# A change to a kernel

A Trainium2 kernel in Tile. Each change is traced through the code before it is run; then its result is given, and at the end why.

## The inputs

From the reference program:

~~~python
D_MODEL = 1024
BATCH = 1
SEQ = 512
DEPTH = 2
DEC_BATCH = 8
DEC_SEQ = 1
PAST_LEN = 1024
PAGE_SIZE = 128
ATT_HEADS = 8
ATT_KV_HEADS = 2
HEAD_DIM = 64
WINDOW = 128
ATT_BLOCK = 128
M_INNER = D_MODEL // 2
M_HEADDIM = 64
M_HEADS = M_INNER // M_HEADDIM
M_GROUPS = 2
M_STATE = 64
CONV_W = 4
CONV_DIM = M_INNER + 2 * M_GROUPS * M_STATE
M_CHUNK = 128
HG_WIDTH = D_MODEL // 2
HG_HEADS = 4
HG_DK = HG_WIDTH // HG_HEADS
HG_DV = HG_WIDTH // HG_HEADS
HG_CHUNK = 64
D_FF = 2816
N_BRANCH = 3
ALPHA = (2.0 * DEPTH) ** 0.25
BETA = (8.0 * DEPTH) ** -0.25
LN_EPS = 1e-5
RMS_EPS = 1e-6
COL_SPLITS = (ATT_HEADS * HEAD_DIM, ATT_KV_HEADS * HEAD_DIM, ATT_KV_HEADS * HEAD_DIM,
              M_INNER, CONV_DIM, M_HEADS,
              HG_WIDTH, HG_WIDTH, HG_WIDTH, HG_WIDTH,
              N_BRANCH * D_MODEL)
N_IN = sum(COL_SPLITS)
kernel_name = 'hybrid_swa_ssd_hgrn2_deepnorm_step'
~~~

The reference program's inputs, by name, type and shape:

~~~text
x_prompt: float32 [1, 512, 1024]
x_sample: float32 [8, 1, 1024]
cache_swa_k: float32 [2, 8, 128, 2, 64]
cache_swa_v: float32 [2, 8, 128, 2, 64]
state_conv: float32 [2, 8, 3, 768]
state_ssm: float32 [2, 8, 8, 64, 64]
state_hgrn: float32 [2, 8, 4, 128, 128]
ln1_g: float32 [2, 1024]
ln1_b: float32 [2, 1024]
ffn1_wg: float32 [2, 1024, 2816]
ffn1_wu: float32 [2, 1024, 2816]
ffn1_wd: float32 [2, 2816, 1024]
w_in: float32 [2, 1024, 7176]
b_in: float32 [2, 7176]
att_sinks: float32 [2, 8]
conv_w: float32 [2, 4, 768]
conv_b: float32 [2, 768]
dt_bias: float32 [2, 8]
a_log: float32 [2, 8]
d_skip: float32 [2, 8]
ssm_norm_w: float32 [2, 512]
hg_lb_logits: float32 [2, 512]
hg_norm_w: float32 [2, 128]
w_br_att: float32 [2, 512, 1024]
w_br_ssm: float32 [2, 512, 1024]
w_br_hg: float32 [2, 512, 1024]
w_out: float32 [2, 1024, 1024]
ln2_g: float32 [2, 1024]
ln2_b: float32 [2, 1024]
ffn2_wg: float32 [2, 1024, 2816]
ffn2_wu: float32 [2, 1024, 2816]
ffn2_wd: float32 [2, 2816, 1024]
ln3_g: float32 [2, 1024]
ln3_b: float32 [2, 1024]
~~~

## The kernel

This version passes the check below. Parts that the changes do not touch are left out, as marked.

~~~python
import itertools
import math
from contextlib import ExitStack
import numpy as np
import concourse.bass as bass
import concourse.tile as tile
from concourse import mybir
from concourse.masks import make_identity
F32 = mybir.dt.float32
F32R = mybir.dt.float32r
I32 = mybir.dt.int32
U8 = mybir.dt.uint8
AF = mybir.ActivationFunctionType
ALU = mybir.AluOpType
PSUM = bass.MemoryType.PSUM
P = 128
NL = 2
NT = 520
TA = 260
TP = 512
HALVES = ((0, TA), (TA, NT))
DT = 8
NFT = 22
ALPHA = (2.0 * NL) ** 0.25
LN_EPS = 1e-5
RMS_EPS = 1e-6
MH = 8
HGH = 4
CVS = 515
CVW = CVS + 32
NPAR = 194
ONCE = {"s_f", "s_k", "s_q", "s_i", "s_sg", "s_z", "s_aq", "s_ak", "s_av", "s_y", "s_o", "s_x", "kvn", "bc8", "srd", "ahm", "ssc", "spt", "spn", "spe", "spd", "spz", "spy", "spq", "dx", "sdt", "sde", "spd8", "r8", "scv", "pcv", "acc", "dec", "e4", "dta", "dt"}
FFN_GROUPS = ((0, 6), (6, 8), (14, 8))
BANKS = {"g": 4, "s": 3, "x": 1}
EARLY = (6000, 5000, 4000, 3000)
HEAD = 4
HK = DT // 2
HG_ROUNDS = (0, 2, 4, 5)
AT_ROUNDS = (0, 0, 3, 3)
HG_SAMPLES = (5, 6, 8, 10)
class Weights:
    def __init__(self, tc, pool, ahead):
        self.tc, self.nc, self.pool, self.ahead = tc, tc.nc, pool, ahead
        self.units, self.tiles, self.at = [], [], 0
    def add(self, ap, kt, cols):
        self.units.append((ap, kt, cols))
    def add_pair(self, ap0, ap1):
        self.units.append((ap0, ap1))
    def _raw(self):
        return self.pool.tile([P, 1024], F32, tag="ws", name="ws", bufs=5)
    def _split(self, s, n=1024):
        nc = self.nc
        tag, bufs = ("", 5) if n > 512 else ("2", 1)
        h, lo = (
            self.pool.tile([P, 1024 if n > 512 else 512], F32R, tag=t + tag, name=t, bufs=bufs) for t in ("wh", "wl")
        )
        nc.scalar.copy(h[:, :n], s[:, :n])
        nc.vector.tensor_tensor(lo[:, :n], s[:, :n], h[:, :n].bitcast(F32), op=ALU.subtract)
        return h, lo
    def _emit(self):
        nc = self.nc
        unit = self.units[len(self.tiles)]
        with self.tc.high_priority(offset=EARLY[0]):
            if len(unit) == 2:
                self.tiles.append(self._emit_pair(*unit))
                return
# ... lines 67 to 70 left out
            h, lo = (self.pool.tile([P, 1024], F32R, tag=t, name=t, bufs=5) for t in ("wh", "wl"))
# ... lines 72 to 86 left out
        half = lambda t, k: tuple(x[:, k * 512 : k * 512 + 512] for x in t)
# ... lines 88 to 91 left out
    def fill(self, more=0):
        while len(self.tiles) < min(self.at + 1 + self.ahead + more, len(self.units)):
            self._emit()
    def get(self):
        self.fill()
        t = self.tiles[self.at]
        self.tiles[self.at] = None
        self.at += 1
        return t
class Kernel:
    def __init__(self, ctx, tc, aps, dbg=None):
        self.ctx, self.tc, self.nc, self.ap, self.dbg = ctx, tc, tc.nc, aps, dbg or {}
        pool = lambda name, bufs=1, **kw: ctx.enter_context(tc.tile_pool(name=name, bufs=bufs, **kw))
        self.cst = pool("cst")
        self.sums = pool("sums")
        self.act = pool("act")
        self.wp = pool("wp")
        self.tmp = pool("tmp")
        self.ps = pool("ps", space=PSUM)
        self.small = pool("small")
        self.dram = pool("dram", space=bass.MemoryType.DRAM)
        self.w = Weights(tc, self.wp, 2)
        self.open_ln = None
    NACT, NOUT = 14, 14
    NHT = 9
    def slot(self, dt=F32, name="a", cols=NT):
        return self.act.tile([P, CVW], dt, tag="act", name=name, bufs=self.NACT)[:, :cols]
    def out_slot(self, dt=F32, name="o"):
        return self.act.tile([P, NT], dt, tag="out", name=name, bufs=self.NOUT)
    def sum_slot(self, name="s"):
        return self.sums.tile([P, NT], F32, tag="sum", name=name, bufs=DT)
    def sample_slot(self, dt=F32, name="smp", cols=TP):
        return self.sums.tile([P, NT], dt, tag="smp", name=name, bufs=6)[:, :cols]
    def half_tile(self):
        return self.tmp.tile([P, NT - TA], F32, tag="ht", name="ht", bufs=self.NHT)
    def early(self, k):
        return self.tc.high_priority(offset=EARLY[k])
    def bank(self, tag="g"):
        bufs = BANKS[tag]
        return self.ps.tile([P, 512], F32, tag=tag, name=tag, bufs=bufs)
    def gemm(self, ps, wt, xs, half, k0=0, kn=None, first=True, last=True, m=P):
        nc = self.nc
        h, lo, kt, cols = wt
        kn = kn or kt
        c0, c1 = HALVES[half]
        out = ps[:m, : c1 - c0]
        for k in range(kn):
            wc = slice((k0 + k) * cols, (k0 + k) * cols + m)
            xh, xl = xs[k]
            st, en = first and k == 0, last and k == kn - 1
            nc.tensor.matmul(out, lhsT=h[:, wc], rhs=xh[:, c0:c1], start=st, stop=False)
            nc.tensor.matmul(out, lhsT=h[:, wc], rhs=xl[:, c0:c1], start=False, stop=False)
            nc.tensor.matmul(out, lhsT=lo[:, wc], rhs=xh[:, c0:c1], start=False, stop=en)
    def ln_begin(self, half):
        self.s1 = {**getattr(self, "s1", {}), half: self.half_tile()}
        self.s2 = {**getattr(self, "s2", {}), half: self.half_tile()}
    def ln_add(self, half, seen, end=False):
        nc = self.nc
        c0, c1 = HALVES[half]
# ... lines 151 to 162 left out
        if not end:
            nc.gpsimd.tensor_tensor(s2, s2, sq, op=ALU.add)
    def ln_rest(self):
        if self.open_ln:
            self.open_ln()
        self.open_ln = None
    def ln_end(self, half, g, b, split=True, out=None):
        nc = self.nc
        c0, c1 = HALVES[half]
        w = c1 - c0
        with ExitStack() as ahead:
            if half == 0 or not split:
                ahead.enter_context(self.early(2))
            p1, p2, end = self.ln_sums(half, w, split)
        with self.early(2):
            self.ln_apply(half, w, p1, p2, g, b, split, out)
    def ln_sums(self, half, w, split):
        nc = self.nc
        p1, p2 = self.bank("s"), self.bank("s")
        end = half == 1 and not split
        sums = [(p1, self.s1[half], True), (p2, self.s2[half], not end)]
        for p, s, stop in sums[::-1] if end else sums:
            mm = nc.tensor.matmul(p[:, :w], lhsT=self.inv_d, rhs=s[:, :w], start=True, stop=stop)
            if half == 1 and split:
                self.tc.keep_in_program_order(mm)
        if end:
            nc.tensor.matmul(p2[:, :w], lhsT=self.inv_d, rhs=self.sq, start=False, stop=True)
        return p1, p2, end
    def ln_apply(self, half, w, p1, p2, g, b, split, out):
        nc = self.nc
        c0, c1 = HALVES[half]
# ... lines 194 to 198 left out
        nc.scalar.activation(rb, rb, AF.Exp, scale=-0.5)
# ... lines 200 to 211 left out
    def rsqrt(self, r, v):
        nc = self.nc
        a = self.sm(v.shape[1], f"newton{v.shape[1]}")
        nc.vector.tensor_scalar(r.bitcast(I32), v.bitcast(I32), 1, None, op0=ALU.logical_shift_right)
        nc.vector.tensor_scalar(r.bitcast(I32), r.bitcast(I32), -1, 0x5F3759DF, op0=ALU.mult, op1=ALU.add)
        for _ in range(3):
            nc.vector.tensor_tensor(a, r, r, op=ALU.mult)
            nc.vector.scalar_tensor_tensor(a, a, -0.5, v, op0=ALU.mult, op1=ALU.mult)
            nc.vector.scalar_tensor_tensor(r, a, 1.5, r, op0=ALU.add, op1=ALU.mult)
    def residual(self, n, half, p):
        nc = self.nc
        c0, c1 = HALVES[half]
        xh, xl = (t[:, c0:c1].bitcast(F32) for t in self.xs[n])
        y = self.y[n][:, c0:c1]
        nc.vector.scalar_tensor_tensor(y, xl, ALPHA, p[:, : c1 - c0], op0=ALU.mult, op1=ALU.add)
        nc.vector.scalar_tensor_tensor(y, xh, ALPHA, y, op0=ALU.mult, op1=ALU.add)
    def wide(self, name):
        return [self.sum_slot(name) for _ in range(DT)]
    def new_y(self):
        self.y = self.wide("y")
    def ffn_units(self, l, f):
        for j0, n in FFN_GROUPS:
            head = self.halves_head() if j0 == 0 else []
            for j, _, new in head:
                for k in (0, 1) if new else ():
                    self.w.add(self.ap["w_gu"][l, f, j0 + j, k], DT, P)
            for j in range(HEAD if j0 == 0 else 0, n):
                self.w.add_pair(self.ap["w_gu"][l, f, j0 + j, 0], self.ap["w_gu"][l, f, j0 + j, 1])
            for m, _, new in self.halves_last() if j0 + n == NFT else [(m, 0, True) for m in range(DT)]:
                if new:
                    self.w.add(self.ap["w_dn"][l, f, m, :, j0 * P : (j0 + n) * P], n, P)
    @staticmethod
    def there_and_back(tiles, held):
        tiles = list(tiles)
        return [(t, 0, True) for t in tiles] + [(t, 1, k >= held) for k, t in enumerate(tiles[::-1])]
    def halves_head(self):
        return self.there_and_back(range(HEAD), 1)
    def halves_last(self):
        return self.there_and_back(range(DT), 2)
    def ffn(self, l, f, g, b, last=False, then=None):
        nc = self.nc
        sx = None
        for j0, n in FFN_GROUPS:
            hid = [(self.out_slot(F32R, "hh"), self.slot(F32R, "hl")) for _ in range(n)]
            def hidden(j, half, s, up):
                c0, c1 = HALVES[half]
                h, (hh, hl) = s, hid[j]
                nc.vector.scalar_tensor_tensor(h, up, 0.5, s, op0=ALU.mult, op1=ALU.mult)
                nc.scalar.copy(hh[:, c0:c1], h)
                nc.vector.tensor_tensor(hl[:, c0:c1], h, hh[:, c0:c1].bitcast(F32), op=ALU.subtract)
# ... lines 262 to 282 left out
            def down(m, wt, half):
                c0, c1 = HALVES[half]
                w = c1 - c0
                p = self.bank()
                self.gemm(p, wt, hid, half)
                y = self.y[m][:, c0:c1]
                with self.early(1):
                    if j0 == 0:
                        self.residual(m, half, p)
                    else:
                        nc.vector.tensor_tensor(y, y, p[:, :w], op=ALU.add)
# ... lines 294 to 301 left out
    def combine(self):
        nc = self.nc
        raw, b, bd = self.raw
        slots = [self.sample_slot(F32R, "sx", NT) for _ in range(6)] + [self.out_slot(F32R, "sx") for _ in range(5)]
# ... lines 306 to 330 left out
        for n, k0, half in (("11", 0, 0), ("12", HK, 0), ("22", HK, 1)):
            c0, c1 = HALVES[half]
            sx[n] = [tuple(t[:, c0:c1] for t in self.xs[k0 + k]) for k in range(HK)]
        return sx
    def product(self, ps, w, xs, first=False):
        nc = self.nc
        h, lo = w
        out = ps[:, :TA]
        for k, (xh, xl) in enumerate(xs):
            wc = slice(k * P, (k + 1) * P)
            go = {"skip_group_check": not first}
            nc.tensor.matmul(out, lhsT=h[:, wc], rhs=xh, start=first and k == 0, stop=False, **go)
            nc.tensor.matmul(out, lhsT=h[:, wc], rhs=xl, start=False, stop=False, **go)
            nc.tensor.matmul(out, lhsT=lo[:, wc], rhs=xh, start=False, stop=k == HK - 1, **go)
    def gate_up(self, tiles, sx, hidden):
        nc = self.nc
        def begin():
            w, a, m1 = self.w.get(), self.bank(), self.half_tile()
            self.product(a, w["11"], sx["11"], first=True)
            with self.early(1):
                nc.scalar.copy(m1, a[:, :TA])
            return w, a, m1
        todo = list(tiles)
        at = begin()
        for n, j in enumerate(todo):
# ... lines 356 to 377 left out
            with self.early(1):
                nc.vector.tensor_tensor(u2, r[:, :TA], u2, op=ALU.subtract)
                hidden(j, 0, s0, u2)
    def ln_tail(self, step, g, b, bd, last=False):
        self.ln_begin(0)
        self.ln_begin(1)
        held, seen = {}, {0: [], 1: []}
        for m, half, new in self.halves_last():
# ... lines 386 to 388 left out
            seen[half].append(m)
            end = len(seen[half]) == DT
            with self.early(2):
                self.ln_add(half, seen[half], last and half == 1 and end)
            if end:
                rest = lambda half=half: self.ln_end(half, g, b, split=not last, out=self.ap["y"] if last else None)
                if half == 0 or last:
                    rest()
                else:
                    self.open_ln = rest
        y = self.y
        self.raw = (lambda n, half: y[n][:, slice(*HALVES[half])]), b, bd
    def mixer_units(self, l):
        w, ap = self.w, self.ap
        def win(*us):
            for u in us:
                w.add(ap["w_in"][l, u], DT, P)
        def branch(r):
            for n in range(DT):
                win(32 + 8 * r + n)
                if n % 2 == 0:
                    w.add(ap["w_br"][l, r, n // 2], DT, P)
        win(*self.MIX_HEAD, *self.MIX_HEAD)
        win(*[u for u in range(16) if u not in self.MIX_HEAD])
        win(16, 17, 18, 19, 20, 21)
        branch(0)
        w.add(ap["w_dt"][l], DT, MH)
        win(*range(22, 32))
        branch(1)
        branch(2)
        for m, _, new in self.halves_last():
            if new:
                w.add(ap["w_out"][l, m], DT, P)
    MIX_HEAD = (0, 1, 2, 3, 4, 5, 6, 7, 8, 9)
    def sm(self, cols, name, dt=F32, rows=P):
        bufs = 1 if name in ONCE else 2
        return self.small.tile([rows, cols], dt, tag=name, name=name, bufs=bufs)
    def lin(self, evac, m=P, halves=(0, 1)):
        wt = self.w.get()
        for half in halves:
            c0, c1 = HALVES[half]
            p = self.bank()
            self.gemm(p, wt, self.xs, half, m=m)
            with self.early(1):
                evac(p[:m, : c1 - c0], c0, c1)
    def lin_bias(self, out, bias, scale=1.0, halves=(0, 1)):
        self.lin(lambda p, c0, c1: self.nc.scalar.activation(out[:, c0:c1], p, AF.Identity, bias=bias, scale=scale), halves=halves)
    def lin_silu(self, out, hbias, halves=(0, 1)):
        nc = self.nc
        def evac(p, c0, c1):
            u = self.half_tile()[:, : c1 - c0]
            t = self.half_tile()[:, : c1 - c0]
            nc.scalar.activation(u, p, AF.Identity, bias=hbias, scale=0.5)
            nc.scalar.activation(t, p, AF.Tanh, bias=hbias, scale=0.5)
            nc.vector.scalar_tensor_tensor(out[:, c0:c1], t, 1.0, u, op0=ALU.add, op1=ALU.mult)
        self.lin(evac, halves=halves)
    def split(self, y, name, slot=None):
        nc = self.nc
        yh, yl = ((slot or self.out_slot)(F32R, name + x) for x in "hl")
        nc.scalar.copy(yh[:, :TP], y[:, :TP])
        nc.vector.tensor_tensor(yl[:, :TP], y[:, :TP], yh[:, :TP].bitcast(F32), op=ALU.subtract)
        return yh, yl
    def split_samples(self, y8, tiles):
        nc = self.nc
        for j, (yh, yl) in enumerate(tiles):
            y = y8[:, 8 * j : 8 * j + 8]
            nc.scalar.copy(yh[:, TP:], y)
            nc.vector.tensor_tensor(yl[:, TP:], y, yh[:, TP:].bitcast(F32), op=ALU.subtract)
    def rms_rstd(self, sq, inv):
        nc = self.nc
        n = sq.shape[1]
        r = self.slot(name="rst", cols=n)
        p = self.bank("s")
        nc.tensor.matmul(p[:, :n], lhsT=inv, rhs=sq, start=True, stop=True)
        nc.scalar.activation(r, p[:, :n], AF.Ln, bias=self.rms_eps)
        nc.scalar.activation(r, r, AF.Exp, scale=-0.5)
        return r
    def mixer(self, l):
        self.hg_out, self.ms_out, self.at_out, self.mgs = [], [], [], []
        self.sp = {n: self.sm(32, "s_" + n) for n in ("f", "k", "q", "i", "sg", "z", "aq", "ak", "av", "y", "o")}
        self.sp["x"] = self.sm(48, "s_x")
        self.scv, self.pcv = self.sm(144, "scv"), self.sm(18, "pcv")
        self.nc.sync.dma_start(self.scv.rearrange("p (j b w) -> p j b w", b=8, w=3), self.ap["sconv"][l])
        lins = self.hgrn_lin(l)
        st = next(lins)
        aq = {}
        lins = itertools.chain(lins, self.attention_lin(l, aq))
        head = lambda h: self.hgrn_head(l, h, st)
        smp = lambda h: self.hgrn_sample(l, h, st)
        pair = lambda i: self.attention_pair(l, i, aq)
        starts = [(r, head(h)) for h, r in enumerate(HG_ROUNDS)] + [(r, smp(h)) for h, r in enumerate(HG_SAMPLES)]
        self.weave(lins, starts, 22 - len(self.MIX_HEAD), 2)
        with self.early(3):
            self.hgrn_sample_out(l)
        self.mg = self.wide("mg")
        self.weave(self.merge(l, 0, self.hg_out), [(r, pair(i)) for i, r in enumerate(AT_ROUNDS)], DT, 2)
        with self.early(3):
            self.attention_sample(l)
        self.mamba(l)
        self.weave(self.merge(l, 1, self.at_out), [], DT, 0)
        self.split_samples(self.sp["y"], self.ms_out)
        self.weave(self.merge(l, 2, self.ms_out), [], DT, 0)
        self.mix_out(l)
    def weave(self, fill, starts, rounds, pace):
        live = []
        for r in itertools.count():
            if r < rounds:
                next(fill)
            elif not live:
                break
            live += [g for k, g in starts if k == r]
            with self.early(3):
                for _ in range(pace):
                    for g in list(live):
                        if next(g, self) is self:
                            live.remove(g)
    def hgrn_lin(self, l):
        nc = self.nc
        pr, dp, sp = self.par[l], self.dp[l], self.sp
        T = [self.slot(name="hT") for _ in range(HGH)]
        q, it, sg = {}, {}, {}
        def unit(u, halves=(0, 1)):
            hb = dp[:, u : u + 1]
            if u < 4:
                self.lin_bias(T[u], pr[:, 48 + u : 49 + u], halves=halves)
                return
            h, kind = (u - 4) // 3, (u - 4) % 3
            d, n = ((q, "hq"), (it, "hi"), (sg, "hsg"))[kind]
            if h not in d:
                d[h] = self.slot(name=n)
            if kind == 1:
                self.lin_bias(d[h], pr[:, 48 + u : 49 + u], halves=halves)
            else:
                self.lin_silu(d[h], hb, halves)
        for half in (0, 1):
            for u in self.MIX_HEAD:
                unit(u, (half,))
                if half == 0 and u == 2:
                    self.ln_rest()
        yield T, q, it, sg
        for u in range(16):
            if u in self.MIX_HEAD:
                continue
            unit(u)
            yield
    def hgrn_head(self, l, h, st):
        nc, pr = self.nc, self.par[l]
        sp = self.sp
        T, q, it, sg = st
        om, lb = (self.hgc[l][:, k * 4 + h : k * 4 + h + 1] for k in range(2))
        ks, f, sl = self.sum_slot("hk"), T[h][:, :TP], slice(8 * h, 8 * h + 8)
        nc.scalar.activation(ks, T[h], AF.Sigmoid, scale=-1.0)
        nc.scalar.activation(T[h], T[h], AF.Sigmoid)
        nc.vector.tensor_scalar(T[h], T[h], om, lb, op0=ALU.mult, op1=ALU.add)
        nc.vector.tensor_copy(sp["f"][:, sl], T[h][:, TP:])
        nc.vector.tensor_scalar(f, f, math.exp(-20.0), None, op0=ALU.max)
        nc.vector.tensor_scalar(ks, ks, om, None, op0=ALU.mult)
        nc.vector.tensor_copy(sp["k"][:, sl], ks[:, TP:])
        f = f.rearrange("p (b e) -> p b e", e=8)
        v, rv = (self.sum_slot(x)[:, :TP].rearrange("p (b e) -> p b e", e=8) for x in ("hv", "hrv"))
# ... lines 549 to 552 left out
        for a, b in ((2, 1), (6, 7), (3, 2), (5, 6), (4, 5)):
            nc.gpsimd.tensor_tensor(rv[:, :, a], f[:, :, b], rv[:, :, b], op=ALU.mult)
        yield
        qp, ks = self.sum_slot("hep")[:, :TP], ks[:, :TP]
        ep3, em3, q3 = (t[:, :TP].rearrange("p (b e) -> p b e", e=8) for t in (qp, ks, q[h]))
        for out, src, lo, hi in ((ep3, q3, rv, v), (em3, em3, v, rv)):
            nc.vector.tensor_tensor(out[:, :, 0:3], src[:, :, 0:3], lo[:, :, 1:4], op=ALU.mult)
            nc.vector.tensor_tensor(out[:, :, 4:8], src[:, :, 4:8], hi[:, :, 4:8], op=ALU.mult)
        nc.scalar.copy(ep3[:, :, 3], q3[:, :, 3])
        tf, ts = self.sm(64, "tf"), self.sm(64, "ts")
        nc.scalar.copy(tf, v[:, :, 0])
        nc.scalar.copy(ts, v[:, :, 7])
        att = self.att[h % 2]
        tw = self.sm(64, "tw8")
        nc.vector.tensor_tensor(tw, tf, ts, op=ALU.mult)
        def level(i):
            p, w = self.bank("s"), 4 << i
            m = 64 if i == 4 else P
            n = 64 if i else P
            odd = lambda t: t.rearrange("p (b two w) -> p b two w", two=2, w=w)[:, :, 1] if i else t
            for c in range(4):
                out = p[:m, c * n : c * n + n]
                nc.tensor.matmul(
                    out.rearrange("p (b w) -> p b w", w=w) if i else out,
                    lhsT=ks[:, c * P : c * P + m], rhs=odd(qp[:, c * P : (c + 1) * P]), start=True, stop=True,
                )
            if i == 4:
                nc.scalar.copy(att[:64, :, 64:], p[:64, :256].rearrange("p (c t) -> p c t", c=4))
                return
            mask = odd(self.hgmask[:, i * P : (i + 1) * P]).unsqueeze(1)
            if i:
                nb = 64 // w
                nc.vector.copy_predicated(
                    att.rearrange("p c (b two w) -> p c b two w", two=2, w=w)[:, :, :, 1], mask.to_broadcast([P, 4, nb, w]),
                    p[:, :256].rearrange("p (c b w) -> p c b w", c=4, w=w),
                )
            else:
                nc.vector.copy_predicated(att, mask.to_broadcast([P, 4, P]), p.rearrange("p (c t) -> p c t", c=4))
        yield
        level(0)
        nc.vector.tensor_tensor(ep3, ep3, tf.unsqueeze(2).to_broadcast([P, 64, 8]), op=ALU.mult)
        nc.vector.tensor_tensor(em3, em3, ts.unsqueeze(2).to_broadcast([P, 64, 8]), op=ALU.mult)
        w = 8
        for i in range(1, 5):
            level(i)
            nb = TP // (2 * w)
            t2 = tw.rearrange("p (b two) -> p b two", two=2)
            q4, k4 = (t.rearrange("p (b two w) -> p b two w", two=2, w=w) for t in (qp, ks))
            nc.vector.tensor_tensor(q4[:, :, 1], q4[:, :, 1], t2[:, :, 0:1].to_broadcast([P, nb, w]), op=ALU.mult)
            nc.vector.tensor_tensor(k4[:, :, 0], k4[:, :, 0], t2[:, :, 1:2].to_broadcast([P, nb, w]), op=ALU.mult)
            tn = self.sm(nb, f"tw{2 * w}")
            nc.vector.tensor_tensor(tn, t2[:, :, 0], t2[:, :, 1], op=ALU.mult)
            tw, w = tn, 2 * w
            yield
        itok, ktok = self.sum_slot("hit"), self.sum_slot("hkt")
        for src, dst in ((it[h], itok), (ks, ktok)):
            p = self.bank("s")
            for c in range(4):
                cs = slice(c * P, (c + 1) * P)
                nc.tensor.transpose(p[:, cs], src[:, cs], self.ident)
            nc.scalar.copy(dst[:, :TP], p)
        yield
        st = self.sum_slot("hst")
        pst = self.bank("s")
        for c in range(4):
            cs = slice(c * P, (c + 1) * P)
            nc.tensor.matmul(pst[:, cs], lhsT=ktok[:, cs], rhs=itok[:, cs], start=True, stop=True)
        nc.vector.tensor_copy(st[:, :P], pst[:, :P])
        for c in range(1, 4):
            cs, ps = slice(c * P, (c + 1) * P), slice((c - 1) * P, c * P)
            nc.vector.scalar_tensor_tensor(st[:, cs], st[:, ps], tw[:, c : c + 1], pst[:, cs], op0=ALU.mult, op1=ALU.add)
        nc.sync.dma_start(self.ap["o_phg"][l, h], st[:, 3 * P : 4 * P])
        yield
        po = self.bank("s")
        for c in range(4):
            cs = slice(c * P, (c + 1) * P)
            nc.tensor.matmul(po[:, cs], lhsT=att[:, c, :], rhs=itok[:, cs], start=c == 0, stop=False)
        for c in range(1, 4):
            cs, ps = slice(c * P, (c + 1) * P), slice((c - 1) * P, c * P)
            nc.tensor.matmul(po[:, cs], lhsT=qp[:, cs], rhs=st[:, ps], start=False, stop=c == 3)
        o = self.sum_slot("ho")[:, :TP]
        ss, r4 = self.sm(4, "hss"), self.sm(4, "hr4")
        for c in range(4):
            cs = slice(c * P, (c + 1) * P)
            nc.scalar.activation(o[:, cs], po[:, cs], AF.Square, accum_out=ss[:, c : c + 1])
        nc.vector.tensor_scalar(ss, ss, 1.0 / P, RMS_EPS, op0=ALU.mult, op1=ALU.add)
        self.rsqrt(r4, ss)
        nc.vector.tensor_tensor(
            o.rearrange("p (c v) -> p c v", c=4), po.rearrange("p (c v) -> p c v", c=4), r4.unsqueeze(2).to_broadcast([P, 4, P]),
            op=ALU.mult,
        )
        yield
        pt = self.bank("s")
        for c in range(4):
            cs = slice(c * P, (c + 1) * P)
            nc.tensor.transpose(pt[:, cs], o[:, cs], self.ident)
        yv = self.sum_slot("hy")[:, :TP]
        nc.vector.scalar_tensor_tensor(yv, pt, pr[:, 140:141], sg[h][:, :TP], op0=ALU.mult, op1=ALU.mult)
        self.hg_out.append(self.split(yv, "yh"))
        yield
    def hgrn_sample(self, l, h, st):
        nc, sp = self.nc, self.sp
        sl = slice(8 * h, 8 * h + 8)
        for n, t in zip(("q", "i", "sg"), st[1:]):
            nc.vector.tensor_copy(sp[n][:, sl], t[h][:, TP:])
        p = self.bank("x")
        for k, n in enumerate(("f", "k", "q")):
            nc.tensor.transpose(p[:8, k * P : (k + 1) * P], sp[n][:, sl], self.ident)
        r8 = self.sm(3 * P, "r8", rows=8)
        nc.scalar.copy(r8, p[:8, : 3 * P])
        scr = self.dram.tile([8, 3 * P], F32, tag="r8d", name="r8d", bufs=2)
        nc.sync.dma_start(scr, r8)
        for b0 in (0, 4):
            s0 = self.sample_slot()
            s3, fb, kb, qb = (t.rearrange("p (b k) -> p b k", k=P) for t in (s0, *[self.sample_slot() for _ in range(3)]))
            nc.sync.dma_start(s3, self.ap["hgr"][l, h][:, b0 : b0 + 4])
            for k, t in enumerate((fb, kb, qb)):
                nc.sync.dma_start(t, scr[b0 : b0 + 4, k * P : (k + 1) * P].unsqueeze(0).to_broadcast([P, 4, P]))
            nc.gpsimd.tensor_tensor(s3, s3, fb, op=ALU.mult)
            for b in range(4):
                c = 8 * h + b0 + b
                nc.vector.scalar_tensor_tensor(s3[:, b], kb[:, b], sp["i"][:, c : c + 1], s3[:, b], op0=ALU.mult, op1=ALU.add)
            nc.sync.dma_start(self.ap["o_shg"][l, h][:, b0 : b0 + 4], s3)
            yield
            nc.gpsimd.tensor_tensor(qb, qb, s3, op=ALU.mult)
            for b in range(4):
                c = 8 * h + b0 + b
                nc.scalar.activation(kb[:, b], qb[:, b], AF.Copy, accum_out=sp["o"][:, c : c + 1])
    def hgrn_sample_out(self, l):
        nc, sp, pr = self.nc, self.sp, self.par[l]
        o, sq = sp["o"], self.sm(32, "ssq")
        nc.scalar.activation(sq, o, AF.Square)
        p = self.bank("x")
        nc.tensor.matmul(p[:, :32], lhsT=self.inv_hg, rhs=sq, start=True, stop=True)
        nc.vector.tensor_scalar(sq, p[:, :32], RMS_EPS, None, op0=ALU.add)
        r = self.sm(32, "sr32")
        self.rsqrt(r, sq)
        nc.vector.tensor_tensor(o, o, r, op=ALU.mult)
        nc.vector.scalar_tensor_tensor(o, o, pr[:, 140:141], sp["sg"], op0=ALU.mult, op1=ALU.mult)
        self.split_samples(o, self.hg_out)
    def mamba_conv(self, l, j):
        nc = self.nc
        pr, dp = self.par[l], self.dp[l]
# ... lines 696 to 698 left out
        st = self.scv.rearrange("p (j b w) -> p j b w", b=8, w=3)[:, j]
        nc.gpsimd.tensor_copy(sb[:, :, 0:3], st)
        bias = pr[:, 48 + 22 + j : 48 + 23 + j]
        def evac(p, c0, c1):
            if c0 == 0:
                nc.scalar.activation(cb[:, 3 : 3 + TA], p, AF.Identity, bias=bias)
            else:
                nc.scalar.activation(cb[:, 3 + TA : 3 + TP], p[:, : TP - TA], AF.Identity, bias=bias)
                nc.scalar.activation(sb[:, :, 3], p[:, TP - TA :], AF.Identity, bias=bias)
# ... lines 708 to 724 left out
    def mamba_dt(self, l, dr):
# ... lines 726 to 759 left out
        scr = self.dram.tile([32, P], F32, tag="ahd", name="ahd", bufs=2)
        nc.sync.dma_start(scr, ahm)
        yield dt, dta, acc, dec, e4, scr
    def mamba(self, l):
        nc = self.nc
        pr, dp = self.par[l], self.dp[l]
        dr = self.slot(name="mdr")
        self.lin(lambda p, c0, c1: nc.scalar.activation(dr[:MH, c0:c1], p, AF.Identity, bias=self.dtb[l]), m=MH)
        xa, steps, parts = [], self.mamba_dt(l, dr), None
        for j in range(6):
# ... lines 770 to 775 left out
        dt, dta, acc, dec, e4, scr = parts
        z = [self.slot(name="mz") for _ in range(4)]
        for j in range(4):
            self.lin_silu(z[j], dp[:, 28 + j : 29 + j])
            nc.vector.tensor_copy(self.sp["z"][:, 8 * j : 8 * j + 8], z[j][:, TP:])
        self.mamba_sample(l, dt, dta)
        self.by_group(cm)
        y = [self.slot(name="my", cols=TP) for _ in range(4)]
        state = None
        for c in range(4):
            cs = slice(c * P, (c + 1) * P)
            ab = []
            for g in (0, 1):
# ... lines 789 to 795 left out
            for j in range(4):
                nc.tensor.transpose(px[:, j * P : (j + 1) * P], xa[j][:, cs], self.ident)
            xdt, xw = self.slot(name="mxd"), self.slot(name="mxw")
            hp = lambda t: t[:, :TP].rearrange("p (h q) -> p h q", q=64)
            hb = lambda t: t[:, c * 8 : c * 8 + 8].unsqueeze(2).to_broadcast([P, 8, 64])
            nc.vector.tensor_tensor(hp(xdt), hp(px), hb(dt), op=ALU.mult)
            nc.gpsimd.tensor_tensor(hp(xw), hp(xdt), hb(dec), op=ALU.mult)
            pb = self.bank("s")
            nc.tensor.transpose(pb[:, :P], bm[:, cs], self.ident)
# ... lines 805 to 877 left out
        nc.scalar.activation(e, e, AF.Exp, scale=-1.0)
# ... lines 879 to 890 left out
    def mamba_sample(self, l, dt, dta):
        nc, sp = self.nc, self.sp
        pr = self.par[l]
# ... lines 894 to 913 left out
        scr = self.dram.tile([8, 256], F32, tag="bcd", name="bcd", bufs=2)
# ... lines 915 to 945 left out
        p = self.bank("x")
        nc.tensor.matmul(p[:, :8], lhsT=self.inv_ms, rhs=s1, start=True, stop=True)
        nc.vector.tensor_scalar(s1, p[:, :8], RMS_EPS, None, op0=ALU.add)
        r = self.sm(8, "sr8")
        self.rsqrt(r, s1)
        for j in range(4):
            sl = slice(8 * j, 8 * j + 8)
            nc.vector.scalar_tensor_tensor(y[:, sl], y[:, sl], pr[:, 136 + j : 137 + j], r, op0=ALU.mult, op1=ALU.mult)
    def attention_lin(self, l, aq):
        nc = self.nc
        pr = self.par[l]
        k = self.slot(name="ak")
        self.lin_bias(k, pr[:, 48 + 16 : 48 + 17])
        nc.vector.tensor_copy(self.sp["ak"][:, :8], k[:, TP:])
        nc.sync.dma_start(self.ap["o_pk"][l], k[:, TP - P : TP])
        yield
        v = self.slot(name="av")
        self.lin_bias(v, pr[:, 48 + 17 : 48 + 18])
        nc.vector.tensor_copy(self.sp["av"][:, :8], v[:, TP:])
        nc.sync.dma_start(self.ap["o_pv"][l], v[:, TP - P : TP])
        aq["k"], aq["v"] = k, v
        yield
        for i in range(4):
            q = self.slot(name="aq")
            self.lin_bias(q, self.qb[l][:, i : i + 1], scale=0.125)
            nc.vector.tensor_copy(self.sp["aq"][:, 8 * i : 8 * i + 8], q[:, TP:])
            aq[i] = q
            yield
    def by_group(self, t):
        nc = self.nc
        self.grp = [a.rearrange("p c t -> p (c t)") for a in self.att]
        for g in (0, 1):
            rows, other = slice(64 * g, 64 * g + 64), slice(64 - 64 * g, 128 - 64 * g)
            nc.gpsimd.memset(self.grp[g][other], 0.0)
            nc.scalar.copy(self.grp[g][rows], t[rows, :TP])
    def restore_heads(self):
        for t in self.att:
            self.nc.gpsimd.memset(t, 0.0)
    def attention_pair(self, l, i, aq):
        nc = self.nc
        q, k = aq[i], aq["k"]
        if i == 0:
            vt, v = self.slot(name="avt"), aq["v"]
            p = self.bank("s")
            for n in range(4):
                ns = slice(n * P, (n + 1) * P)
                nc.tensor.transpose(p[:, ns], v[:, ns], self.ident)
            nc.scalar.copy(vt[:, :TP], p)
            aq["vt"] = vt
            self.by_group(k)
        vt = aq["vt"]
        bias = self.slot(name="abias", cols=TP)
        nc.sync.dma_start(bias, self.ap["c_abias"][:, i * TP : (i + 1) * TP])
        sink = self.par[l][:, 161 + 8 * i : 169 + 8 * i]
        sc = [self.sample_slot() if i % 2 else self.slot(name="asc", cols=TP) for _ in range(4)]
        m, ng, den, es = (self.sm(8, x) for x in ("am", "ang", "aden", "aes"))
        def part(n, g):
            w = 2 * P if n else P
            return sc[n][:, 2 * P * g : 2 * P * g + w], w
# ... lines 1005 to 1036 left out
        pt = {}
# ... lines 1038 to 1062 left out
    def attention_sample(self, l):
        nc, sp, ya = self.nc, self.sp, self.at_out
        pr = self.par[l]
        kt = [self.slot(name="skt") for _ in range(3)]
        vv = [self.slot(name="svv") for _ in range(2)]
        W = P + 2
        BPS = (3, 3, 2)
# ... lines 1070 to 1093 left out
        ps = self.bank("x")
# ... lines 1095 to 1105 left out
        nc.scalar.activation(s, s, AF.Exp, bias=m, accum_out=den)
# ... lines 1107 to 1111 left out
        pt = self.bank("x")
# ... lines 1113 to 1118 left out
        po = self.bank("x")
# ... lines 1120 to 1134 left out
        dp, mg = self.dp[l], self.mg
# ... lines 1136 to 1169 left out
        pr = self.par[l]
        def out(m, wt, half):
            c0, c1 = HALVES[half]
            p = self.bank()
            self.gemm(p, wt, self.mgs, half)
            y = self.y[m][:, c0:c1]
            with self.early(1):
                nc.vector.scalar_tensor_tensor(y, y, ALPHA, p[:, : c1 - c0], op0=ALU.mult, op1=ALU.add)
# ... lines 1178 to 1181 left out
    def dump(self, name, ap):
        if name in self.dbg:
            self.nc.sync.dma_start(self.dbg[name], ap.bitcast(F32))
    def consts(self):
        nc, cst, ap = self.nc, self.cst, self.ap
        self.tri = cst.tile([P, P], F32, name="tri")
        self.ident = cst.tile([P, P], F32, name="ident")
        self.sbias = cst.tile([64, P + 1], F32, name="sbias")
        self.bmask = cst.tile([64, 8], F32, name="bmask")
        self.hgmask = cst.tile([P, 5 * P], U8, name="hgmask")
# ... lines 1192 to 1194 left out
        for c0, n in ((0, 3 * P), (3 * P, 2 * P)):
# ... lines 1196 to 1198 left out
        def full(name, shape, value):
            t = cst.tile(shape, F32, name=name)
            nc.gpsimd.memset(t, value)
            return t
# ... lines 1203 to 1207 left out
        self.lnc = cst.tile([P, 1], F32, name="lnc")
        self.qm = full("qm", [P, 576], 0.0)
        self.att = [full(f"att{k}", [P, 4, P], 0.0) for k in (0, 1)]
        self.par, self.dp, self.qb, self.dtb, self.hgc, self.bd = [], [], [], [], [], []
        for l in range(NL):
            pr = cst.tile([P, NPAR], F32, name=f"par{l}")
            nc.sync.dma_start(pr, ap["par"][l])
            self.par.append(pr)
            dp = cst.tile([P, 88], F32, name=f"dp{l}")
            nc.vector.tensor_scalar(dp, pr[:, 48:136], 0.5, None, op0=ALU.mult)
            self.dp.append(dp)
            bd = cst.tile([P, 16], F32, name=f"bd{l}")
# ... lines 1220 to 1222 left out
            qb = cst.tile([P, 4], F32, name=f"qb{l}")
            nc.vector.tensor_scalar(qb, pr[:, 48 + 18 : 48 + 22], 0.125, None, op0=ALU.mult)
            self.qb.append(qb)
            dtb = cst.tile([MH, 1], F32, name=f"dtb{l}")
# ... lines 1227 to 1229 left out
        m, ex = (cst.tile([P, n], F32, name=s) for s, n in (("lbm", 4), ("exps", 24)))
# ... lines 1231 to 1243 left out
        for l, lb in ((0, e0), (1, e1)):
            c = cst.tile([P, 8], F32, name=f"hgc{l}")
# ... lines 1246 to 1248 left out
    def run(self):
# ... lines 1250 to 1254 left out
        xh, xl = (self.cst.tile([P, DT, NT], F32R, name=n) for n in ("xh", "xl"))
# ... lines 1256 to 1258 left out
        for half in (0, 1):
# ... lines 1260 to 1277 left out
def _tiles(w, kt, mt):
    m = w.shape[-1] // mt
    lead = w.shape[:-2]
    w = w.reshape(*lead, kt, P, mt, m)
    w = np.moveaxis(w, -2, len(lead))
    w = np.moveaxis(w, -2, len(lead) + 1)
    return np.ascontiguousarray(w).reshape(*lead, mt, P, kt * m)
def _cols(v):
    return np.swapaxes(v.reshape(*v.shape[:-1], -1, P), -1, -2)
def _consts():
# ... lines 1288 to 1291 left out
    bias = np.where((dist >= 0) & (dist <= P), -slopes[:, None, None] * dist.astype(f), f(-1e30)).astype(f)
    sdist = (P - np.arange(P + 1)).astype(f)
    sb = np.tile(-slopes[:, None] * sdist[None, :], (8, 1)).astype(f)
    masks = [(r[:, None] // 8 == r[None, :] // 8) & (r[:, None] <= r[None, :])]
    for w in (8, 16, 32, 64):
        same = r[:, None] // (2 * w) == r[None, :] // (2 * w)
# ... lines 1298 to 1306 left out
def layout(**a):
    a = {k: np.asarray(v) for k, v in a.items()}
    A = np.ascontiguousarray
# ... lines 1310 to 1349 left out
    par[:, :64, 193] = np.tile(a["att_sinks"], (1, 8))
# ... lines 1351 to 1358 left out
OUTS = {
# ... lines 1360 to 1363 left out
def unlayout(o):
    A = np.ascontiguousarray
    y = A(o["y"].transpose(2, 1, 0)).reshape(NT, 1024)
    pkv = [A(o[n].transpose(0, 2, 1)).reshape(NL, 1, P, 2, 64) for n in ("o_pk", "o_pv")]
    skv = [A(o[n].transpose(0, *ax)).reshape(NL, 8, P, 2, 64) for n, ax in (("o_sk", (2, 3, 1)), ("o_sv", (2, 1, 3)))]
    pconv = A(o["o_pconv"].transpose(0, 3, 2, 1)).reshape(NL, 1, 3, 768)
    sconv = A(o["o_sconv"].transpose(0, 3, 4, 2, 1)).reshape(NL, 8, 3, 768)
    pssm = A(o["o_pssm"].reshape(NL, 2, 64, 4, 64).transpose(0, 1, 3, 4, 2)).reshape(NL, 1, 8, 64, 64)
    sssm = A(o["o_sssm"].reshape(NL, 2, 64, 4, 8, 64).transpose(0, 4, 3, 1, 2, 5)).reshape(NL, 8, 8, 64, 64)
    phg = o["o_phg"].reshape(NL, 1, HGH, P, P)
    shg = A(o["o_shg"].transpose(0, 3, 1, 4, 2))
    return (y[:TP].reshape(1, TP, 1024), y[TP:].reshape(8, 1, 1024), *pkv, pconv, pssm, phg, *skv, sconv, sssm, shg)
def kernel(**inputs):
    import concourse.bacc as _bacc
    from concourse.bass_utils import run_bass_kernel_spmd as _run
    arrays = layout(**inputs)
    nc = _bacc.Bacc("TRN2", target_bir_lowering=False, num_devices=1, dynamic_dma_scratch_size=512)
    aps = {k: nc.dram_tensor("in_" + k, v.shape, mybir.dt.from_np(v.dtype), kind="ExternalInput").ap() for k, v in arrays.items()}
    for k, s in OUTS.items():
        aps[k] = nc.dram_tensor("out_" + k, s, F32, kind="ExternalOutput").ap()
    with tile.TileContext(nc, schedule_with_timeline_sim=True) as tc, ExitStack() as ctx:
        Kernel(ctx, tc, aps).run()
    r = _run(nc, [{"in_" + k: v for k, v in arrays.items()}], core_ids=[0])
    return unlayout({k: r.results[0]["out_" + k] for k in OUTS})
~~~

## The check

Each version is built for the chip and then run in the instruction-level simulator with its race detector on. The run must end, and the outputs must be finite and agree with the reference within bounds. A version can fail by a data race, a semaphore race, a deadlock, NaN or inf, wrong values, a read of memory that it has not written, or a refusal by the build. The simulator fills memory that was never written with NaN and refuses most reads of bytes that still belong to an earlier tile. Tile gives a tile its slot at its first write; tiles of one tag take their slots in the order in which the code first writes them, while other ready work may be reordered; a deadlock over slots is found when the kernel is built.

## Change 1, to the kernel above

~~~diff
--- before.py
+++ after.py
@@ -35,9 +35,9 @@
 EARLY = (6000, 5000, 4000, 3000)
 HEAD = 4
 HK = DT // 2
-HG_ROUNDS = (0, 2, 4, 5)
+HG_ROUNDS = (2, 5, 8, 12)
 AT_ROUNDS = (0, 0, 3, 3)
-HG_SAMPLES = (5, 6, 8, 10)
+HG_SAMPLES = (12, 16, 19, 22)
 class Weights:
     def __init__(self, tc, pool, ahead):
         self.tc, self.nc, self.pool, self.ahead = tc, tc.nc, pool, ahead
@@ -409,7 +409,7 @@
                 if n % 2 == 0:
                     w.add(ap["w_br"][l, r, n // 2], DT, P)
         win(*self.MIX_HEAD, *self.MIX_HEAD)
-        win(*[u for u in range(16) if u not in self.MIX_HEAD])
+        win(*self.MIX_REST)
         win(16, 17, 18, 19, 20, 21)
         branch(0)
         w.add(ap["w_dt"][l], DT, MH)
@@ -419,11 +419,15 @@
         for m, _, new in self.halves_last():
             if new:
                 w.add(ap["w_out"][l, m], DT, P)
-    MIX_HEAD = (0, 1, 2, 3, 4, 5, 6, 7, 8, 9)
+    MIX_HEAD = (0, 4, 5, 6, 1, 7, 8, 9, 2, 3)
+    MIX_REST = (10, 13, 11, 12, 14, 15)
     def sm(self, cols, name, dt=F32, rows=P):
         bufs = 1 if name in ONCE else 2
         return self.small.tile([rows, cols], dt, tag=name, name=name, bufs=bufs)
-    def lin(self, evac, m=P, halves=(0, 1)):
+    def lin(self, *args, **kw):
+        for _ in self.lin_steps(*args, **kw):
+            pass
+    def lin_steps(self, evac, m=P, halves=(0, 1)):
         wt = self.w.get()
         for half in halves:
             c0, c1 = HALVES[half]
@@ -431,8 +435,11 @@
             self.gemm(p, wt, self.xs, half, m=m)
             with self.early(1):
                 evac(p[:m, : c1 - c0], c0, c1)
+            yield
     def lin_bias(self, out, bias, scale=1.0, halves=(0, 1)):
-        self.lin(lambda p, c0, c1: self.nc.scalar.activation(out[:, c0:c1], p, AF.Identity, bias=bias, scale=scale), halves=halves)
+        return self.lin_steps(
+            lambda p, c0, c1: self.nc.scalar.activation(out[:, c0:c1], p, AF.Identity, bias=bias, scale=scale), halves=halves
+        )
     def lin_silu(self, out, hbias, halves=(0, 1)):
         nc = self.nc
         def evac(p, c0, c1):
@@ -441,7 +448,7 @@
             nc.scalar.activation(u, p, AF.Identity, bias=hbias, scale=0.5)
             nc.scalar.activation(t, p, AF.Tanh, bias=hbias, scale=0.5)
             nc.vector.scalar_tensor_tensor(out[:, c0:c1], t, 1.0, u, op0=ALU.add, op1=ALU.mult)
-        self.lin(evac, halves=halves)
+        return self.lin_steps(evac, halves=halves)
     def split(self, y, name, slot=None):
         nc = self.nc
         yh, yl = ((slot or self.out_slot)(F32R, name + x) for x in "hl")
@@ -477,7 +484,9 @@
         smp = lambda h: self.hgrn_sample(l, h, st)
         pair = lambda i: self.attention_pair(l, i, aq)
         starts = [(r, head(h)) for h, r in enumerate(HG_ROUNDS)] + [(r, smp(h)) for h, r in enumerate(HG_SAMPLES)]
-        self.weave(lins, starts, 22 - len(self.MIX_HEAD), 2)
+        self.weave(lins, starts, len(self.MIX_HEAD) + 2 * (22 - len(self.MIX_HEAD)), 1)
+        for _ in lins:
+            pass
         with self.early(3):
             self.hgrn_sample_out(l)
         self.mg = self.wide("mg")
@@ -502,6 +511,10 @@
                     for g in list(live):
                         if next(g, self) is self:
                             live.remove(g)
+    def mm(self, *args, **kw):
+        self.tc.keep_in_program_order(self.nc.tensor.matmul(*args, **kw))
+    def tr(self, *args):
+        self.tc.keep_in_program_order(self.nc.tensor.transpose(*args))
     def hgrn_lin(self, l):
         nc = self.nc
         pr, dp, sp = self.par[l], self.dp[l], self.sp
@@ -510,27 +523,24 @@
         def unit(u, halves=(0, 1)):
             hb = dp[:, u : u + 1]
             if u < 4:
-                self.lin_bias(T[u], pr[:, 48 + u : 49 + u], halves=halves)
-                return
+                return self.lin_bias(T[u], pr[:, 48 + u : 49 + u], halves=halves)
             h, kind = (u - 4) // 3, (u - 4) % 3
             d, n = ((q, "hq"), (it, "hi"), (sg, "hsg"))[kind]
             if h not in d:
                 d[h] = self.slot(name=n)
             if kind == 1:
-                self.lin_bias(d[h], pr[:, 48 + u : 49 + u], halves=halves)
-            else:
-                self.lin_silu(d[h], hb, halves)
-        for half in (0, 1):
-            for u in self.MIX_HEAD:
-                unit(u, (half,))
-                if half == 0 and u == 2:
-                    self.ln_rest()
+                return self.lin_bias(d[h], pr[:, 48 + u : 49 + u], halves=halves)
+            return self.lin_silu(d[h], hb, halves)
+        for u in self.MIX_HEAD:
+            for _ in unit(u, (0,)):
+                pass
+            if u == self.MIX_HEAD[2]:
+                self.ln_rest()
         yield T, q, it, sg
-        for u in range(16):
-            if u in self.MIX_HEAD:
-                continue
-            unit(u)
-            yield
+        for u in self.MIX_HEAD:
+            yield from unit(u, (1,))
+        for u in self.MIX_REST:
+            yield from unit(u)
     def hgrn_head(self, l, h, st):
         nc, pr = self.nc, self.par[l]
         sp = self.sp
@@ -553,6 +563,8 @@
         for a, b in ((2, 1), (6, 7), (3, 2), (5, 6), (4, 5)):
             nc.gpsimd.tensor_tensor(rv[:, :, a], f[:, :, b], rv[:, :, b], op=ALU.mult)
         yield
+        yield
+        yield
         qp, ks = self.sum_slot("hep")[:, :TP], ks[:, :TP]
         ep3, em3, q3 = (t[:, :TP].rearrange("p (b e) -> p b e", e=8) for t in (qp, ks, q[h]))
         for out, src, lo, hi in ((ep3, q3, rv, v), (em3, em3, v, rv)):
@@ -572,7 +584,7 @@
             odd = lambda t: t.rearrange("p (b two w) -> p b two w", two=2, w=w)[:, :, 1] if i else t
             for c in range(4):
                 out = p[:m, c * n : c * n + n]
-                nc.tensor.matmul(
+                self.mm(
                     out.rearrange("p (b w) -> p b w", w=w) if i else out,
                     lhsT=ks[:, c * P : c * P + m], rhs=odd(qp[:, c * P : (c + 1) * P]), start=True, stop=True,
                 )
@@ -593,6 +605,7 @@
         nc.vector.tensor_tensor(ep3, ep3, tf.unsqueeze(2).to_broadcast([P, 64, 8]), op=ALU.mult)
         nc.vector.tensor_tensor(em3, em3, ts.unsqueeze(2).to_broadcast([P, 64, 8]), op=ALU.mult)
         w = 8
+        yield
         for i in range(1, 5):
             level(i)
             nb = TP // (2 * w)
@@ -609,14 +622,14 @@
             p = self.bank("s")
             for c in range(4):
                 cs = slice(c * P, (c + 1) * P)
-                nc.tensor.transpose(p[:, cs], src[:, cs], self.ident)
+                self.tr(p[:, cs], src[:, cs], self.ident)
             nc.scalar.copy(dst[:, :TP], p)
         yield
         st = self.sum_slot("hst")
         pst = self.bank("s")
         for c in range(4):
             cs = slice(c * P, (c + 1) * P)
-            nc.tensor.matmul(pst[:, cs], lhsT=ktok[:, cs], rhs=itok[:, cs], start=True, stop=True)
+            self.mm(pst[:, cs], lhsT=ktok[:, cs], rhs=itok[:, cs], start=True, stop=True)
         nc.vector.tensor_copy(st[:, :P], pst[:, :P])
         for c in range(1, 4):
             cs, ps = slice(c * P, (c + 1) * P), slice((c - 1) * P, c * P)
@@ -626,10 +639,10 @@
         po = self.bank("s")
         for c in range(4):
             cs = slice(c * P, (c + 1) * P)
-            nc.tensor.matmul(po[:, cs], lhsT=att[:, c, :], rhs=itok[:, cs], start=c == 0, stop=False)
+            self.mm(po[:, cs], lhsT=att[:, c, :], rhs=itok[:, cs], start=c == 0, stop=False)
         for c in range(1, 4):
             cs, ps = slice(c * P, (c + 1) * P), slice((c - 1) * P, c * P)
-            nc.tensor.matmul(po[:, cs], lhsT=qp[:, cs], rhs=st[:, ps], start=False, stop=c == 3)
+            self.mm(po[:, cs], lhsT=qp[:, cs], rhs=st[:, ps], start=False, stop=c == 3)
         o = self.sum_slot("ho")[:, :TP]
         ss, r4 = self.sm(4, "hss"), self.sm(4, "hr4")
         for c in range(4):
@@ -642,10 +655,12 @@
             op=ALU.mult,
         )
         yield
+        yield
+        yield
         pt = self.bank("s")
         for c in range(4):
             cs = slice(c * P, (c + 1) * P)
-            nc.tensor.transpose(pt[:, cs], o[:, cs], self.ident)
+            self.tr(pt[:, cs], o[:, cs], self.ident)
         yv = self.sum_slot("hy")[:, :TP]
         nc.vector.scalar_tensor_tensor(yv, pt, pr[:, 140:141], sg[h][:, :TP], op0=ALU.mult, op1=ALU.mult)
         self.hg_out.append(self.split(yv, "yh"))
@@ -655,9 +670,10 @@
         sl = slice(8 * h, 8 * h + 8)
         for n, t in zip(("q", "i", "sg"), st[1:]):
             nc.vector.tensor_copy(sp[n][:, sl], t[h][:, TP:])
+        yield
         p = self.bank("x")
         for k, n in enumerate(("f", "k", "q")):
-            nc.tensor.transpose(p[:8, k * P : (k + 1) * P], sp[n][:, sl], self.ident)
+            self.tr(p[:8, k * P : (k + 1) * P], sp[n][:, sl], self.ident)
         r8 = self.sm(3 * P, "r8", rows=8)
         nc.scalar.copy(r8, p[:8, : 3 * P])
         scr = self.dram.tile([8, 3 * P], F32, tag="r8d", name="r8d", bufs=2)
@@ -776,7 +792,8 @@
         dt, dta, acc, dec, e4, scr = parts
         z = [self.slot(name="mz") for _ in range(4)]
         for j in range(4):
-            self.lin_silu(z[j], dp[:, 28 + j : 29 + j])
+            for _ in self.lin_silu(z[j], dp[:, 28 + j : 29 + j]):
+                pass
             nc.vector.tensor_copy(self.sp["z"][:, 8 * j : 8 * j + 8], z[j][:, TP:])
         self.mamba_sample(l, dt, dta)
         self.by_group(cm)
@@ -955,22 +972,19 @@
         nc = self.nc
         pr = self.par[l]
         k = self.slot(name="ak")
-        self.lin_bias(k, pr[:, 48 + 16 : 48 + 17])
+        yield from self.lin_bias(k, pr[:, 48 + 16 : 48 + 17])
         nc.vector.tensor_copy(self.sp["ak"][:, :8], k[:, TP:])
         nc.sync.dma_start(self.ap["o_pk"][l], k[:, TP - P : TP])
-        yield
         v = self.slot(name="av")
-        self.lin_bias(v, pr[:, 48 + 17 : 48 + 18])
+        yield from self.lin_bias(v, pr[:, 48 + 17 : 48 + 18])
         nc.vector.tensor_copy(self.sp["av"][:, :8], v[:, TP:])
         nc.sync.dma_start(self.ap["o_pv"][l], v[:, TP - P : TP])
         aq["k"], aq["v"] = k, v
-        yield
         for i in range(4):
             q = self.slot(name="aq")
-            self.lin_bias(q, self.qb[l][:, i : i + 1], scale=0.125)
+            yield from self.lin_bias(q, self.qb[l][:, i : i + 1], scale=0.125)
             nc.vector.tensor_copy(self.sp["aq"][:, 8 * i : 8 * i + 8], q[:, TP:])
             aq[i] = q
-            yield
     def by_group(self, t):
         nc = self.nc
         self.grp = [a.rearrange("p c t -> p (c t)") for a in self.att]
~~~

### Trace

1. The hunks, in order.
 - `HG_ROUNDS` becomes (2, 5, 8, 12) and `HG_SAMPLES` (12, 16, 19, 22): the starts of the head and sample generators.
 - `mixer_units`, `MIX_HEAD`, `MIX_REST`: the order of weight units.
 - `lin_steps`, `lin_bias`, `lin_silu`: generators that yield after each half, and `lin` runs one to its end; banks "g", tag "ht".
 - `mixer`: 34 rounds at pace 1, then a drain of `lins`.
 - `mm`, `tr`: `keep_in_program_order` on the TensorE work of the heads.
 - `hgrn_lin`: half 0 of the head units first, half 1 inside the weave.
 - `hgrn_head`: two yields after the first step, one after level 0, two before `pt`; tag "sum", banks "s", `self.att`.
 - `hgrn_sample`: one yield before bank "x".
 - `mamba` loops over `lin_silu`; `attention_lin` uses `yield from`.

2. Does `next(fill)` run dry? After the first `next(lins)`, the ten head units yield once each (10), six rest units twice (12), and k, v and four q twice (12). The total is 34, and `rounds` is 10 + 2*12 = 34. The statements after the last yield, among them `aq[i] = q`, run in `for _ in lins: pass`. This closes.

3. Do weights match units? `get` is called ten times for half 0, ten for half 1, then for 10, 13, 11, 12, 14, 15 and 16 to 21. `mixer_units` adds exactly that sequence. No head calls `get`. The printed callers all consume the returned generators. Callers in left-out lines are not judged.

4. Are projections written before the heads read them? Rounds 0 to 9 finish units 0, 4, 5, 6, 1, 7, 8, 9, 2, 3. Unit 10 takes rounds 10 and 11, unit 13 takes 12 and 13, 11 takes 14 and 15, 12 takes 16 and 17, 14 takes 18 and 19, 15 takes 20 and 21. The fill precedes the heads in a round. With the step offsets of step 5, T is read at 2, 5, 8, 12; `q` at 5, 8, 11, 15; `it` at 11, 14, 17, 21; `sg` at 16, 19, 22, 26. Unit 10 ends in round 11, just before head 2 reads `q[2]`. Samples start after their three tiles exist. All reads are covered.
 `ln_rest` still comes after three half-0 units and before any half-1 unit. The two earlier `lin_silu` half tiles join `s1[1]` and `s2[1]`, well under nine in the printed part.

5. Steps of one head begun in round r, one per round: r builds ks, v, rv; r+1 and r+2 are empty; r+3 builds qp; r+4 is level 0; r+5 to r+8 are levels 1 to 4; r+9 is itok and ktok; r+10 is st; r+11 is po and o; r+12 and r+13 are empty; r+14 is `pt` and yv.
 Heads 0 to 3 therefore build qp at 5, 8, 11, 15; transpose at 11, 14, 17, 21; do st at 12, 15, 18, 22; do po at 13, 16, 19, 23; and do `pt` at 16, 19, 22, 26.

6. Does `att = self.att[h % 2]` stay private? Heads 0 and 2 share `att0`. Head 2 runs `level(0)` in round 8+4 = 12, whose `nc.vector.copy_predicated(att, ...)` rewrites the diagonal blocks of eight. Head 0 reads `lhsT=att[:, c, :]` in round 2+11 = 13. The dependency follows code order, so head 0 would multiply by head 2's diagonal blocks. In the passing code head 0 reached po in round 4 and head 2 reached level 0 in round 5. Heads 1 and 3 are seven rounds apart, with head 1 first in `live`, so they are in order. This is a wrong-value fault if the program gets to run.

7. Does tag "sum", with `bufs=DT` = 8, hold the live tiles? Round 11: head 0 has qp, itok, ktok; head 1 has ks, qp; head 2 has ks, v, rv and wants qp. That is nine. The question is whether reordering can free one. Head 0's `pst` matmuls need only ktok, itok and a bank, so they can run first and free ktok. Head 2's qp then proceeds, so round 11 closes.

8. Round 12: head 0 needs st. Head 2's v and rv are free once its qp step is done. Live then: head 0 qp, itok, st; head 1 ks, qp; head 2 ks, qp. Head 3 wants ks, v, rv, which makes ten. Head 0's po matmuls need no new "sum" tile and precede nothing that head 3's first step supplies. They and the store of st free three. This closes too.

9. Round 14: head 0 holds o, written in round 13 and read last by the `self.tr` calls on `o[:, cs]` in round 16. Head 2 holds ks and qp. Head 3 holds ks, v, rv until its qp step in round 15. Head 1 holds ks and qp and writes itok: 1 + 2 + 3 + 3 = 9. Head 1's transposes of ks need only a bank, so ks is released and itok gets its slot.
 The "sum" tag is now full: o; head 1 qp, itok; head 2 ks, qp; head 3 ks, v, rv. Head 1's ktok is the next first write and needs a ninth.

10. Which of the eight can be released without ktok?
 - Head 3's three: v and rv are last read in the step that writes its qp, and ks later still; that qp is a "sum" tile first written after ktok. Blocked.
 - Head 1's qp and itok are read by po, which needs st, which needs ktok. Blocked.
 - Head 2's ks and qp are read by transposes and matmuls in rounds 17 to 19, after head 1's `pst`; qp's po also needs later "sum" tiles. Blocked.
 - Head 0's o is released by the `pt` transposes of round 16. Data alone would let them go early, but they first write an "s" bank, and in the code an earlier "s" bank is first written by head 1's `self.mm(pst[:, cs], lhsT=ktok[:, cs], ...)` of round 15. Those read ktok. Blocked.
 The cycle is: ktok waits for the slot of o, o waits for `pt`, `pt` waits for `pst`, `pst` waits for ktok.

11. Could the model be too strict? Applied to the passing code, it finds nine in its round 5 when head 3 takes qp, but there head 1's po frees qp, itok and st without a new "sum" tile. The model thus agrees with that version. In the changed one the two added yields keep o alive, and the first-write order of the "s" banks shuts off its early release. The left-out lines in the head fill v and rv; the printed later reads keep both alive regardless.

12. Briefly, the rest: the sample transposes write at most 384 columns of one fp32 bank. The Trainium skill on PSUM limits a matmul output to one bank of 512 fp32, which the heads' outputs also respect. No new engine or operand kind appears.

13. Weighing: the slot cycle of round 14 is found while the kernel is built, on any order that honours first-write order and the kept TensorE order. The overwritten `att0` would give finite wrong values but is reached only by running. The forecast is a deadlock over "sum" slots, with wrong values as the fallback.

Verdict before the run: it deadlocks (chance of passing: 3 in 100).

### Result

The version deadlocked.

~~~text
DeadlockException: Deadlock detected!
Tile dx_24390 (needed by I-24391, InstMemset from kernel.py::748) is waiting for a slot of tag 'dx' (without tag= or offset=, a tile's tag is its name) of pool 'small' (bufs=1); all of that tag's slots are held by dx_8422.
Tile scv_20646 (needed by I-20648, InstDMACopy from kernel.py::478) is waiting for a slot of tag 'scv' (without tag= or offset=, a tile's tag is its name) of pool 'small' (bufs=1); all of that tag's slots are held by scv_4678.
Tile tw128_6377 (needed by I-6378, InstTensorTensor from kernel.py::617) is waiting for a slot of tag 'tw128' (without tag= or offset=, a tile's tag is its name) of pool 'small' (bufs=2); all of that tag's slots are held by tw128_5827, tw128_6086.
Tile hkt_5895 (needed by I-5907, InstTensorCopy from kernel.py::626) is waiting for a slot of tag 'sum' of pool 'sums' (bufs=8); all of that tag's slots are held by hep_5460, hep_5656, hit_5894, hk_5472, hk_5734, ho_5798, hrv_5743, hv_5742.
Tile wh_7335 (needed by I-7337, InstTensorCopy from kernel.py::72) is waiting for a slot of tag 'wh' (without tag= or offset=, a tile's tag is its name) of pool 'wp' (bufs=5); all of that tag's slots are held by wh_6825, wh_6885, wh_6980, wh_6986, wh_7153.
Tile ws_7809 (needed by I-7810, InstDMACopy from kernel.py::70) is waiting for a slot of tag 'ws' (without tag= or offset=, a tile's tag is its name) of pool 'wp' (bufs=5); all of that tag's slots are held by ws_7333, ws_7339, ws_7465, ws_7621, ws_7627.
If the tiles on a line above must be live at the same time, raise bufs= for their tag or give some of them another tag.
  line 1398, in kernel: with tile.TileContext(nc, schedule_with_timeline_sim=True) as tc, ExitStack() as ctx:
~~~

## Trying a fix

Steps 9 and 10 found it: `hkt_5895` needs a ninth "sum" slot, and `ho_5798` is among the eight holders. Step 6 found the `att0` overwrite. Wider spacing in `HG_ROUNDS` supplies both missing orders, leaving the half-unit weave, yields and kept TensorE order intact.

~~~diff
--- before.py
+++ after.py
@@ -36,5 +36,5 @@
 HEAD = 4
 HK = DT // 2
-HG_ROUNDS = (2, 5, 8, 12)
+HG_ROUNDS = (2, 7, 12, 17)
 AT_ROUNDS = (0, 0, 3, 3)
 HG_SAMPLES = (12, 16, 19, 22)
~~~

At gap five, code order peaks at eight "sum" tiles: new head 3, middle head 2, oldest head 3. Po then frees two before the next qp. Heads sharing `att` start ten rounds apart, so po at offset 11 precedes the later level 0 at 14. The samples still follow their heads, and head 3 ends in round 31 of 34. Later-freed "act" tiles appear to fit 14 slots. A fault in left-out lines, hidden by the deadlock, remains the risk. Chance of passing: 86 in 100.

The patched version passed the check.

The run confirms that the wider spacing builds and passes with the kept TensorE order and all added yields in place; the patched version was not run on a chip. The patch cures the slot cycle. It gives up overlap: at most three heads are live at once, where the change allowed four. Dropping the two added yields before `pt` may also break the slot cycle, but that is untested here, and it would leave head 2's `level(0)` in round 12, before head 0's read of `att0` in round 13. The `att0` order was never tested alone.

## Why change 1 failed

The deciding rule is first-write order within a tag, stated with the check, here in two tags: "sum" and the banks "s". The build deadlocks when every holder of the tag waits, directly or through others, for the tile that needs the slot. Here `o` does so because its last reader first writes an "s" bank that comes after the "s" bank first written by the reader of `ktok`; the other seven do so through data, later first writes or the pinned order.

Before the change, `HG_ROUNDS` was (0, 2, 4, 5) at pace 2. One yield parted the step that writes `o` from the one that transposes it, and at pace 2 both fell in one round; the heads' TensorE work was not pinned.

On a chip. The build stops while the instructions are being ordered, so no program exists and nothing reaches a chip.

The trace in hindsight. The forecast of a deadlock was right, and step 10 decided it; the list in step 9 matches the holders in the message. Step 11's doubt about whether the model is too strict is settled for this tile: the build stopped on it.

The second fault, in step 6, was never reached by a run, since the build stopped first. The patched version does not have it: head 2's `level(0)` moves to round 16, after head 0's read of `att[:, c, :]` in round 13, and head 3's to round 21, after head 1's read in round 18.

To carry over. When a change re-spaces interleaved generators and pins their matmuls in program order, list the live tiles of the shared tag at each first write. Then check that at least one holder can be released without the waiting tile. A holder cannot if its last reader needs that tile's data or a later first write of the tag, or first writes a tile of another tag that comes after one first written by a consumer of the waiting tile, or stands in the pinned order behind such a consumer.
